# A change to a kernel

A Trainium2 kernel in raw Bass. Each change is traced through the code before it is run; then its result is given, and at the end why.

## The inputs

From the reference program:

~~~python
D_MODEL = 1024
BATCH = 1
SEQ = 256
DEPTH = 2
RMS_EPS = 1e-6
GLA_HEADS = 4
GLA_KEY_DIM = 64
GLA_VALUE_DIM = 128
GLA_GATE_RANK = 16
GLA_GATE_NORMALIZER = 16.0
GLA_CHUNK = 64
LRU_WIDTH = 512
LRU_BLOCKS = 8
LRU_CONV_WIDTH = 4
LRU_C = 8.0
DIL_PATTERNS = ((128, 1), (512, 4), (2048, 16))
N_PATTERNS = 3
DIL_HEADS = 4
DIL_HEAD_DIM = 128
ATTN_BLOCK = 128
ROPE_THETA = 500000.0
ROPE_DIMS = DIL_HEAD_DIM // 4
N_BRANCHES = 3
BRANCH_WIDTH = 512
N_EXPERTS = 16
N_GROUPS = 4
EXPERTS_PER_GROUP = N_EXPERTS // N_GROUPS
TOPK_GROUPS = 1
TOP_K = 2
EXPERT_FF = 512
MOE_BLOCK = 256
IN_SPLITS = (GLA_HEADS * GLA_KEY_DIM, GLA_HEADS * GLA_KEY_DIM, GLA_HEADS * GLA_VALUE_DIM,
             GLA_HEADS * GLA_VALUE_DIM, GLA_GATE_RANK, LRU_WIDTH, LRU_WIDTH,
             3 * N_PATTERNS * DIL_HEADS * DIL_HEAD_DIM, N_BRANCHES * D_MODEL)
IN_COLS = sum(IN_SPLITS)
kernel_name = 'hybrid_gla_rglru_dilated_moe'
~~~

The reference program's inputs, by name, type and shape:

~~~text
x: float32 [1, 256, 1024]
positions: int32 [1, 256]
norm1_gain: float32 [2, 1024]
w_in: float32 [2, 1024, 10256]
gla_gate_up: float32 [2, 16, 256]
gla_gate_bias: float32 [2, 256]
gla_out_gain: float32 [2, 128]
lru_conv_w: float32 [2, 4, 512]
lru_conv_b: float32 [2, 512]
lru_w_a: float32 [2, 8, 64, 64]
lru_b_a: float32 [2, 512]
lru_w_x: float32 [2, 8, 64, 64]
lru_b_x: float32 [2, 512]
lru_lambda: float32 [2, 512]
q_norm_gain: float32 [2, 128]
k_norm_gain: float32 [2, 128]
w_branch: float32 [2, 3, 512, 1024]
w_out: float32 [2, 1024, 1024]
norm2_gain: float32 [2, 1024]
router_w: float32 [1024, 16]
router_b: float32 [16]
w_gate: float32 [2, 16, 1024, 512]
w_up: float32 [2, 16, 1024, 512]
w_down: float32 [2, 16, 512, 1024]
~~~

## The kernel

This version passes the check below. Parts that the changes do not touch are left out, as marked.

~~~python
from contextlib import ExitStack
import numpy as np
import concourse.bass as bass
from concourse import mybir
F32 = mybir.dt.float32
F32R = mybir.dt.float32r
I32 = mybir.dt.int32
ALU = mybir.AluOpType
ACT = mybir.ActivationFunctionType
AX = mybir.AxisListType
P = 128
D = 1024
T = 256
NT = T // P
DC = D // P
DEPTH = 2
# ... lines 17 to 20 left out
WC = W // P
# ... lines 22 to 27 left out
NE, NG, FF = 16, 4, 512
FC = FF // P
CAP = 64
PAIRS = NE // 2
NPASS = T // CAP
UNIT = 4096
BLK = 1024
RING = 9
MIX_RING = 3
BASE = 1
C_QK, C_VA, C_OG, C_LOW = 0, 512, 1024, 1536
C_XB = C_LOW + RANK
C_YB = C_XB + W
# ... lines 41 to 45 left out
MIXER_UNITS = ([("in", C_VA), ("in", C_QK), ("in", C_XB), ("in", C_YB), ("in", C_OG)]
               + [("in", C_Q + 512 * p) for p in range(NPAT)]
               + [("in", C_K + 512 * p) for p in range(NPAT)]
               + [("in", C_V + 512 * p) for p in range(NPAT)]
               + [("in", C_G), ("branch", 0), ("in", C_G + 512),
# ... lines 51 to 61 stand in the diff
             ("g", 2, 0), ("g", 2, 1), ("p", 2, 0), ("p", 2, 1))
J_OUT = J_G + len(GATE_JOBS)
J_NORM2 = J_OUT + NT
JOBS = J_NORM2 + NT
STEPS = NH * NT
PIECES = 4
PIECE = UNIT // PIECES
# ... lines 69 to 84 left out
    out, at = {}, 0
# ... lines 86 to 90 left out
CONST, NCONST = columns([
# ... lines 92 to 94 left out
NFIRST = CONST["eps"][1]
PAR, NPAR = columns([
# ... lines 97 to 99 left out
def build(nc, x, positions, const, par, gain1, gain2, w_mix, w_gate, w_up, w_down, out):
    with ExitStack() as ctx:
        def sb(name, shape, dt=F32):
            return ctx.enter_context(nc.sbuf_tensor(name, shape, dt))
# ... lines 104 to 110 left out
        def sem(name):
            return ctx.enter_context(nc.semaphore(name))
        ring = sb("ring", [P, MIX_RING, UNIT])
# ... lines 114 to 120 stand in the diff
        with nc.sbuf_tensor("below_sel", [P, 2 * BLK], F32), nc.sbuf_tensor("sel", [P, NT, 4 * CAP], F32R) as sel, \
                nc.sbuf_tensor("below_selT", [P, 2 * BLK], F32), nc.sbuf_tensor("selT", [P, 2, T], F32R) as selT, \
                nc.sbuf_tensor("below_ys", [P, BLK], F32), nc.sbuf_tensor("ys_hi", [P, D], F32R) as ys_hi, \
                nc.sbuf_tensor("ys_lo", [P, D], F32R) as ys_lo:
            pass
        arena = sb("arena", [P, 16 * BLK])
        with nc.sbuf_tensor("hn_hi", [P, NT, D], F32R) as hn_hi:
# ... lines 128 to 130 left out
        with nc.sbuf_tensor("hT_hi", [P, DC, T], F32R) as hT_hi, nc.sbuf_tensor("hT_lo", [P, DC, T], F32R) as hT_lo:
            pass
        ring_odd = sb("ring_odd", [P, UNIT])
        xs = sb("xs", [P, NT, D])
        cst = sb("cst", [P, NCONST])
        prm = sb("prm", [P, NPAR])
        g2 = sb("g2", [P, DC])
        rwg = sb("rwg", [P, DC, LOW])
        member = sb("member", [P, NT * NE], F32R)
        before_r = sb("before_r", [P, P], F32R)
        ones_r = sb("ones_r", [P, P], F32R)
# ... lines 142 to 148 stand in the diff
        M0 = ctx.enter_context(nc.psum_tensor("M0", [P, 1024], F32))
        M1 = ctx.enter_context(nc.psum_tensor("M1", [P, 1024], F32))
        def c(name):
            a, b = CONST[name]
            return cst[:, a:b]
# ... lines 154 to 156 left out
        def blk(i, n=1, off=0, width=None):
            a = i * BLK + off
            return arena[:, a:a + (width or n * BLK)]
        def h0(a, b):
            return hn[:, a:b]
# ... lines 162 to 174 stand in the diff
        xn = blk(1, 2).rearrange("p (t d) -> p t d", t=NT)
        rope_tmp = blk(8, width=4 * P).rearrange("p (i r) -> p i r", i=4)
        qk_raw = [blk(u) for u in range(2 * NPAT)]
        xc, gate_r, tanh_y, gate_i = blk(3), blk(4), blk(5), blk(6)
# ... lines 179 to 196 left out
        xgT = blk(0, 2).rearrange("p (c s) -> p c s", c=DC)
        selw = blk(2, off=512, width=512).rearrange("p (t s) -> p t s", t=NT)
        silu_g = blk(3, width=FF)
        hs = blk(3, off=FF, width=FF)
        hTs = blk(4, width=FC * P)
# ... lines 202 to 214 left out
        total_pairs = small[0:1, 68:69]
        npass = small[0:1, 69:70]
# ... lines 217 to 222 stand in the diff
        gain1_in = sem("gain1_in")
        par_in, gain2_in = sem("par_in"), sem("gain2_in")
        setup_step, setup_act, rope_ready = sem("setup_step"), sem("setup_act"), sem("rope_ready")
        pairs_known = sem("pairs_known")
# ... lines 227 to 233 left out
        taken = [Signal(f"taken{i}", JOBS // 2, BASE) for i in range(2)]
# ... lines 235 to 259 left out
        logit_ps, rt_max, rt_exp = Signal("logit_ps", 1), Signal("rt_max", 1), Signal("rt_exp", 1)
        member_ready, rank_ps, count_ps = (Signal(n, 1) for n in ("member_ready", "rank_ps", "count_ps"))
# ... lines 262 to 285 stand in the diff
                return flat.rearrange("p (c n) -> p c n", n=512)
            return flat if kind == "out" or at in TIME_MAJOR else flat.rearrange("p (c n) -> p c n", c=DC)
        def source(i):
            _, k, n = PLAN[i]
            if MIXER_UNITS[k][0] == "branch":
# ... lines 291 to 301 left out
        def _(sp):
            x_tiles = x.rearrange("b (t p) d -> p (b t) d", p=P)
            sp.dma_start(xs[:, 0, :], x_tiles[:, 0, :]).then_inc(x_in[0], 16)
# ... lines 305 to 411 stand in the diff
                sp.dma_start(out.rearrange("b (t p) d -> p (b t) d", p=P)[:, t, :], xs[:, t, :]).then_inc(x_out, 16)
            sp.wait_ge(x_out, 16 * NT)
            sp.wait_ge(par_in, 16 * DEPTH)
            sp.wait_ge(gain1_in, 16 * DEPTH)
            sp.wait_ge(gain2_in, 16 * DEPTH)
# ... lines 417 to 424 stand in the diff
                    mm(M0[:, 768:768 + P], ident, ident, start=True, stop=True)
            start = 0
            for l in range(DEPTH):
                def taken_wait(j):
                    pe.wait_ge(taken[j % 2].sem, taken[j % 2].at(l, j // 2 + 1))
                def open_slot(j):
                    pe.wait_ge(taken[j % 2].sem, taken[j % 2].at(l, j // 2))
# ... lines 432 to 532 left out
                def lru_gates(name, dst):
                    wv = q(name).rearrange("p (c n) -> p c n", c=WC)
# ... lines 535 to 570 left out
                def gla_out(n):
# ... lines 572 to 576 left out
                    units = [(hh, g, t) for hh in range(2) for g in range(2) for t in range(NT)]
# ... lines 578 to 597 left out
                def att_transposes(u):
                    dst = (M0, M1)[u % 2]
# ... lines 600 to 721 left out
                mm(M1[:, NE:2 * NE], ones_r[:, :], member[:, 0:NE], start=False, stop=True,
                   skip_group_check=True).then_inc(rank_ps.sem, 1)
                mm(M1[:, 512:512 + NE], ones_r[:, :], member[:, 0:NE], start=True, stop=False, skip_group_check=True)
                mm(M1[:, 512:512 + NE], ones_r[:, :], member[:, NE:2 * NE], start=False, stop=True,
                   skip_group_check=True).then_inc(count_ps.sem, 1)
                stay_busy(3)
                G0, G1 = slotp
                def gather(quad, r, first=False):
                    bank = (r + 1) % 2
                    if r >= 2:
                        pe.wait_ge(xg_sb, 4 * quad + (r - 1))
                    for c2 in range(2):
                        cc = 2 * r + c2
                        o = G0[:, bank * 512 + c2 * 256:bank * 512 + (c2 + 1) * 256]
                        for t in range(NT):
                            for k, part in enumerate((hn_hi, hn_lo)):
                                if first and r in (0, 2) and c2 == 0 and t == k == 1:
                                    pe.wait_ge(hn_lo_ready.sem, hn_lo_ready.at(l, NT + r // 2))
# ... lines 740 to 826 stand in the diff
            A = nc.scalar.activation
            act.dma_start(pos_i[:, :], positions.rearrange("b (t p) -> p (b t)", p=P),
# ... lines 829 to 831 left out
            for l in range(DEPTH):
                high_parts = [0]
                def split_ahead(j, n):
                    for i in range(high_parts[0], min(last_piece(j) + n + 1, len(PLAN))):
                        _, k, _ = PLAN[i]
                        slot = k % MIX_RING
# ... lines 838 to 844 stand in the diff
                                act.wait_ge(job_done.sem, job_done.at(l, PLAN[before][0] + 1))
# ... lines 846 to 855 left out
                def norm_stats(n, t):
                    A(blk(3 + t), xs[:, t, :], ACT.Square, accum_out=ss[:, t:t + 1]).then_inc(rms_sq.sem, 1)
                    act.wait_ge(rms_sq.sem, rms_sq.at(l, NT * n + t + 1))
                    A(sd[:, t:t + 1], ss[:, t:t + 1], ACT.Sqrt, bias=eps, scale=1.0 / D).then_inc(rms_sd.sem, 1)
# ... lines 860 to 864 left out
                for t in range(NT):
                    if l == 0:
                        act.wait_ge(x_in[t], 16)
                    else:
                        act.wait_ge(x_add[t], start + BASE)
# ... lines 870 to 876 left out
                act.wait_ge(par_in, 16 * l + 16)
# ... lines 878 to 880 left out
                A(va, o[:, :], ACT.Copy).then_inc(taken[J_VA % 2].sem, 1)
                act.wait_ge(low_ps.sem, low_ps.at(l, 1))
                A(h0(0, T), M0[:, 512:512 + T], ACT.Copy).then_inc(low_sb.sem, 1)
# ... lines 884 to 886 left out
                A(qk_ch[:, 512:1024], o[:, 512:1024], ACT.Copy).then_inc(taken[J_QK % 2].sem, 1)
# ... lines 888 to 901 left out
                A(xpad[:, :, TAPS - 1:], o[:, :].rearrange("p (c t) -> p c t", c=WC), ACT.Copy)\
                    .then_inc(taken[0].sem, 1)
                split_ahead(J_XB, PIECES)
                o = done(J_YB)
                A(br[1], o[:, :], ACT.Gelu_apprx_tanh).then_inc(taken[1].sem, 1)
# ... lines 907 to 980 left out
                for u in range(6):
# ... lines 982 to 985 left out
                    elif j < J_G:
# ... lines 987 to 989 left out
                        A(v_att[u - 2], o[:, :], ACT.Copy).then_inc(taken[j % 2].sem, 1)
                        split_ahead(j, PIECES)
                    for n in ((), (0, 1), (2,), (3,), (4,), (5,))[u]:
                        act.wait_ge(attT_ps.sem, attT_ps.at(l, n + 1))
                        A(qk_raw[n], (M0, M1)[n % 2][:, :], ACT.Copy).then_inc(attT_sb.sem, 1)
# ... lines 995 to 1001 left out
                for i in range(len(GATE_JOBS)):
# ... lines 1003 to 1017 left out
                    if 0 <= s < STEPS:
# ... lines 1019 to 1022 left out
                        A(probT[:, 0:wide], M1[:, 0:wide], ACT.Copy).then_inc(probT_sb.sem, 1)
                    if kind == "p":
                        split_ahead(j, PIECES)
                    if kind == "g":
# ... lines 1027 to 1029 left out
                        if n == 1:
                            before = J_G + GATE_JOBS.index(("p", 0, half))
                            act.wait_ge(taken[before % 2].sem, taken[before % 2].at(l, before // 2 + 1))
                        if n == 2:
                            act.wait_ge(merged_ready.sem, merged_ready.at(l, half + 1))
                        A(sig[half], o[:, :], ACT.Sigmoid).then_inc(taken[j % 2].sem, 1)
# ... lines 1036 to 1047 left out
                def high_part(t):
                    act.wait_ge(rinv_ready.sem, rinv_ready.at(l, t + 1))
                    A(hn_hi[:, t, :], xs[:, t, :], ACT.Copy, scale=rinv[:, t:t + 1]).then_inc(hn_hi_ready.sem, 1)
# ... lines 1051 to 1054 left out
                act.wait_ge(taken[0].sem, taken[0].at(l, J_OUT // 2 + 1))
# ... lines 1056 to 1058 left out
                act.wait_ge(taken[1].sem, taken[1].at(l, J_OUT // 2 + 1))
# ... lines 1060 to 1063 left out
                act.wait_ge(rt_max.sem, rt_max.at(l, 1))
                A(rt(2), rt(1), ACT.Exp).then_inc(rt_exp.sem, 1)
# ... lines 1066 to 1074 stand in the diff
                    act.wait_ge(selT_sb, it // 2 + 1)
# ... lines 1076 to 1082 stand in the diff
                            .then_inc(y_hi_ready, 1)
                for n in range(PAIRS - 2):
                    pair(start + n, n % 2)
                with act.Fori(start + PAIRS - 2, end, 2) as it:
                    pair(it, 0)
# ... lines 1088 to 1090 left out
        def _(dve):
            v = nc.vector
            setup = [0]
            def first(ins):
# ... lines 1095 to 1108 left out
            for bits in (8, 8, 8, 24):
                scale = 2.0 ** (bits - 1 - np.floor(np.log2(abs(rest))))
                part = np.rint(rest * scale) / scale
# ... lines 1112 to 1118 left out
            v.tensor_scalar(cosb[:, :, :], cosb[:, :, :], float(np.pi / 2), None, ALU.add).then_inc(setup_act, 1)
            start = 0
            for l in range(DEPTH):
# ... lines 1122 to 1129 left out
                def take_done(j):
                    dve.wait_ge(taken[j % 2].sem, taken[j % 2].at(l, j // 2 + 1))
# ... lines 1132 to 1147 left out
                for t in range(NT):
                    inverse_rms(0, t)
                    if t == 0:
                        dve.wait_ge(gain1_in, 16 * l + 16)
# ... lines 1152 to 1155 left out
                for t in range(NT):
                    dve.wait_ge(hT_hi_ready.sem, hT_hi_ready.at(l, t + 1))
                    s = slice(t * P, (t + 1) * P)
                    v.tensor_tensor(hT_lo[:, :, s], slotp[t][:, :].rearrange("p (c t) -> p c t", c=DC), hT_hi[:, :, s],
                                    ALU.subtract).then_inc(taken[t].sem, 1)
# ... lines 1161 to 1363 left out
                    v.tensor_copy(before_r[:, :], c("before")).then_inc(zero_one_ready, 1)
# ... lines 1365 to 1387 left out
                def router_part(t):
                    dve.wait_ge(parts_ps.sem, parts_ps.at(l, t + 1))
                    v.tensor_copy(lparts[t], M0[:, t * 512:t * 512 + P]).then_inc(parts_sb.sem, 1)
# ... lines 1391 to 1444 left out
                ins = v.tensor_tensor(gsel.rearrange("p (t g) -> p t g", t=NT), key, per_tile(red[4], NG), ALU.is_equal)
# ... lines 1446 to 1454 left out
                v.tensor_reduce(red[5], e16(3), AX.X, ALU.add).then_inc(chosen_sum.sem, 1)
                dve.wait_ge(rank_ps.sem, rank_ps.at(l, 1))
                link(v.scalar_tensor_tensor(out=rank2, in0=M1[:, 0:NT * NE].rearrange("p (t e) -> p e t", t=NT),
                                            scalar=1.0, in1=memb.rearrange("p t e -> p e t"),
                                            op0=ALU.add, op1=ALU.mult))
                hot = sel[:, :, :].rearrange("p t (e s) -> p t e s", e=4)
                def choose(e, base):
                    v.tensor_tensor(hot, c("iota")[:, bass.ds(base, CAP)].unsqueeze(1).unsqueeze(1)
                                    .broadcast_to((P, NT, 4, CAP)),
# ... lines 1464 to 1470 stand in the diff
                def select(it, e=None):
                    base = 0
                    if e is None:
                        e = it // 2 % (PAIRS // 2) * 4
                        base = nc.s_assert_within((it - start) // PAIRS * CAP, 0, T,
                                                  skip_runtime_bounds_check_because="npass is at most T / CAP")
                    choose(e, base)
                    weigh(it, e)
                def take_gather(quad, r):
                    dve.wait_ge(xg_ps, 4 * quad + r + 1)
                    bank = (r + 1) % 2
                    v.tensor_tensor(xgT[:, 2 * r:2 * r + 2, :],
                                    slotp[0][:, bank * 512:(bank + 1) * 512].rearrange("p (c s) -> p c s", c=2),
                                    g2[:, 2 * r:2 * r + 2].unsqueeze(2).broadcast_to((P, 2, 4 * CAP)), ALU.mult)\
                        .then_inc(xg_sb, 1)
# ... lines 1486 to 1492 left out
                for r in range(1, 4):
                    take_gather(start // 2, r)
                weigh(start, 0)
                dve.wait_ge(count_ps.sem, count_ps.at(l, 1))
                link(v.tensor_reduce(mxc, M1[0:1, 512:512 + NE], AX.X, ALU.max))
                link(v.tensor_scalar(cmp4, c("caps")[0:1, :], mxc, None, ALU.is_lt))
# ... lines 1499 to 1531 stand in the diff
                        dve.wait_ge(y_hi_ready, 2 * it + half + 1)
# ... lines 1533 to 1553 stand in the diff
    k = np.zeros((P, NCONST), np.float32)
    def put(name, value):
# ... lines 1556 to 1616 left out
        for u, (kind, at) in enumerate(MIXER_UNITS):
# ... lines 1618 to 1643 left out
~~~

## The check

Each version is built for the chip and then run in the instruction-level simulator with its race detector on. The run must end, and the outputs must be finite and agree with the reference within bounds. A version can fail by a data race, a semaphore race, a deadlock, NaN or inf, wrong values, a read of memory that it has not written, or a refusal by the build. The simulator fills memory that was never written with NaN and refuses most reads of bytes that still belong to an earlier tile.

## Change 1, to the kernel above

~~~diff
--- before.py
+++ after.py
@@ -51,11 +51,12 @@
                   ("in", C_G + 1024), ("branch", 1), ("in", C_G + 1536),
                   ("in", C_G + 2048), ("in", C_G + 2560), ("branch", 2),
                   ("out", 0), ("out", 1)])
-MIX_USES = [len(MIXER_UNITS[s::MIX_RING]) if s < MIX_RING else 0 for s in range(RING)]
+MIX_USES = [len(MIXER_UNITS[s::MIX_RING]) for s in range(MIX_RING)]
 MIX_USES[0] -= 1
-GATE, UP, DOWN = (0, 1), (2, 3), (4, 5)
-EARLY, EARLY_ODD, LATE = (0, 1, 2), (6, 7, 8), (3, 4, 5)
-EXPERT_SLOTS = ((GATE, UP), ((6, 7), (8, 3)))
+STAGES = 3
+COUPLES = 2 * STAGES * PAIRS
+USED_BASE, LOADED_BASE = 12, 32
+RING0, RING1, RING2 = 5, 1, 4
 J_NORM1, J_VA, J_QK, J_XB, J_YB, J_OG, J_Q, J_K, J_V, J_G = 0, 2, 3, 4, 5, 6, 7, 10, 13, 16
 GATE_JOBS = (("g", 0, 0), ("p", 0, 0), ("g", 0, 1), ("p", 0, 1),
              ("g", 1, 0), ("p", 1, 0), ("g", 1, 1), ("p", 1, 1),
@@ -114,7 +115,7 @@
         with nc.sbuf_tensor("w_hi", [P, PIECES, PIECE], F32R) as w_hi, \
                 nc.sbuf_tensor("w_lo", [P, PIECES, PIECE], F32R) as w_lo:
             pass
-        ring_down = sb("ring_down", [P, len(DOWN), UNIT])
+        ring_down = sb("ring_down", [P, 2, UNIT])
         with nc.sbuf_tensor("br_hi", [P, 2, BLK], F32R) as br_hi, nc.sbuf_tensor("br_lo", [P, 2, BLK], F32R) as br_lo:
             pass
         ring_up = sb("ring_up", [P, UNIT])
@@ -142,7 +143,7 @@
         cosb = sb("cosb", [P, NT, ROPE])
         sinb = sb("sinb", [P, NT, ROPE])
         small = sb("small", [P, 96])
-        pairs_end = sb("pairs_end", [1, 2], I32)
+        pairs_end = sb("pairs_end", [1, 1], I32)
         pos_i = sb("pos_i", [P, NT], I32)
         turn_f = sb("turn_f", [P, NT * ROPE])
         slotp = [ctx.enter_context(nc.psum_tensor(f"slot{i}", [P, 1024], F32)) for i in range(2)]
@@ -162,13 +163,8 @@
         ident, ones = c("ident"), c("ones")
         eps, one = c("eps"), c("one")
         def slot_mem(slot):
-            if slot in EARLY_ODD[:2]:
-                return blk(8 + 4 * EARLY_ODD.index(slot), 4)
-            if slot == EARLY_ODD[2]:
-                return ring_odd[:, :]
-            if slot == UP[1]:
-                return ring_up[:, :]
-            return ring_down[:, DOWN.index(slot), :] if slot in DOWN else ring[:, slot, :]
+            return (blk(8, 4), ring[:, 1, :], blk(12, 4), ring_up[:, :], ring[:, 2, :], ring[:, 0, :],
+                    ring_down[:, 0, :], ring_down[:, 1, :], ring_odd[:, :])[slot]
         hT = blk(0, 2).rearrange("p (c t) -> p c t", c=DC)
         lparts = [blk(2, off=P * t, width=P) for t in range(NT)]
         gain_b = blk(0)
@@ -217,6 +213,7 @@
         cmp4 = small[0:1, 70:74]
         mxc = small[0:1, 74:75]
         loaded = [sem(f"loaded{s}") for s in range(RING)]
+        mix_loaded = [sem(f"mix_loaded{s}") for s in range(MIX_RING)]
         consts_in, more_consts_in, pos_in, x_out = sem("consts_in"), sem("more_consts_in"), sem("pos_in"), sem("x_out")
         x_in = [sem(f"x_in{t}") for t in range(NT)]
         quarter = [sem(f"quarter{n}") for n in range(PIECES)]
@@ -262,24 +259,29 @@
         chosen_sum = Signal("chosen_sum", 1)
         hn_hi_ready, hn_lo_ready = Signal("hn_hi_ready", NT), Signal("hn_lo_ready", NT + 1)
         sel_ready, sel_hot, xg_ps, xg_sb = sem("sel_ready"), sem("sel_hot"), sem("xg_ps"), sem("xg_sb")
-        gate_ps, gu_ps, silu_ready, h_ready = sem("gate_ps"), sem("gu_ps"), sem("silu_ready"), sem("h_ready")
+        half_used, silu_ready, h_ready = sem("half_used"), sem("silu_ready"), sem("h_ready")
         hT_ps, hT_sb, selT_ps, selT_sb = sem("hT_ps"), sem("hT_sb"), sem("selT_ps"), sem("selT_sb")
-        y_half, y_ps, y_hi_ready, y_lo_ready = sem("y_half"), sem("y_ps"), sem("y_hi_ready"), sem("y_lo_ready")
+        y_half, y_hi_ready, y_lo_ready = sem("y_half"), sem("y_hi_ready"), sem("y_lo_ready")
         mix_ps = sem("mix_ps")
         x_add = [sem(f"x_add{t}") for t in range(NT)]
-        slot_done = (gate_ps, gate_ps, gu_ps, gu_ps, y_ps, y_ps, gate_ps, gate_ps, gu_ps)
         block = ctx.enter_context(nc.Block())
         settled = sem("settled")
         def settle(eng):
             eng.sem_inc(settled, 1)
-        def arrivals(slot, l, start, k):
-            return 16 * (l * MIX_USES[slot] + k - (slot == 0)) + start * (8 if slot in EARLY else 16)
-        def expert_arrivals(slot, l, it):
-            if slot in EARLY:
-                return 16 * (l + 1) * MIX_USES[slot] + 8 * it + 16
-            if slot in EARLY_ODD:
-                return 8 * it + 8
-            return 16 * (l + 1) * MIX_USES[slot] + 16 * (it + 1)
+        def arrivals(slot, l, k):
+            return 16 * (l * MIX_USES[slot] + k - (slot == 0))
+        def gate_done(it):
+            return 6 * it + 2 + USED_BASE
+        def up_done(it):
+            return 6 * it + 4 + USED_BASE
+        def pair_done(it):
+            return 6 * it + 6 + USED_BASE
+        def couple_loaded(l, start, q):
+            slot = q % RING
+            return (16 * start - 32 * l + LOADED_BASE if slot < 3 else 8 * start + 16 * l) + 16 * (q // RING + 1)
+        def couple_loaded_late(l, it, c):
+            slot = c % RING
+            return 16 * it - 32 * l - 16 + 16 * (c // RING) + LOADED_BASE if slot < 3 else 8 * it + 16 * l + 32
         def in_layout(i, flat):
             kind, at = MIXER_UNITS[PLAN[i][1]]
             if kind == "branch":
@@ -305,107 +307,90 @@
             sp.dma_start(cst[:, 0:NFIRST], const[:, 0:NFIRST]).then_inc(consts_in, 16)
             for t in range(1, NT):
                 sp.dma_start(xs[:, t, :], x_tiles[:, t, :]).then_inc(x_in[t], 16)
+            def mixer_unit(l, k):
+                slot = k % MIX_RING
+                dst = ring[:, slot, :]
+                if k == 0:
+                    for n in range(PIECES):
+                        sp.dma_start(dst[:, n * PIECE:(n + 1) * PIECE], w_mix[l, 0, :, n * PIECE:(n + 1) * PIECE])\
+                            .then_inc(quarter[n], 16)
+                    return
+                sp.dma_start(dst, w_mix[l, k]).then_inc(mix_loaded[slot], 16)
+            def first_gain(l):
+                sp.dma_start(gain_b, gain1[l]).then_inc(gain1_in, 16)
+            first_gain(0)
+            mixer_unit(0, 0)
+            sp.dma_start(prm[:, :], par[0]).then_inc(par_in, 16)
+            mixer_unit(0, 1)
+            sp.dma_start(cst[:, NFIRST:], const[:, NFIRST:]).then_inc(more_consts_in, 16)
+            mixer_unit(0, 2)
             start = 0
             for l in range(DEPTH):
                 def unit_used(k):
                     sp.wait_ge(lo_ready.sem, lo_ready.at(l, unit_pieces(k)))
-                def first_gain():
-                    sp.wait_ge(gu_ps, start + BASE)
+                sp.wait_ge(x_add[NT - 1], start + BASE)
+                settle(sp)
+                sp.dma_start(g2[:, :], gain2[l]).then_inc(gain2_in, 16)
+                for k in range(MIX_RING, len(MIXER_UNITS)):
+                    unit_used(k - MIX_RING)
                     settle(sp)
-                    sp.dma_start(gain_b, gain1[l]).then_inc(gain1_in, 16)
-                def mixer_unit(k):
-                    slot = k % MIX_RING
-                    if k < MIX_RING:
-                        sp.wait_ge(slot_done[slot], start + BASE)
-                    else:
-                        unit_used(k - MIX_RING)
-                    settle(sp)
-                    dst = ring[:, slot, :]
-                    if k == 0:
-                        if l == 0:
-                            first_gain()
-                        for n in range(PIECES):
-                            sp.dma_start(dst[:, n * PIECE:(n + 1) * PIECE], w_mix[l, 0, :, n * PIECE:(n + 1) * PIECE])\
-                                .then_inc(quarter[n], 16)
-                            if l and n == 0:
-                                first_gain()
-                        return
-                    sp.dma_start(dst, w_mix[l, k]).then_inc(loaded[slot], 16)
-                for k in range(len(MIXER_UNITS)):
-                    mixer_unit(k)
-                    if k == 0 and l == 0:
-                        sp.dma_start(prm[:, :], par[0]).then_inc(par_in, 16)
-                    if k == 1 and l == 0:
-                        sp.dma_start(cst[:, NFIRST:], const[:, NFIRST:]).then_inc(more_consts_in, 16)
-                    if k == MIX_RING - 1:
-                        sp.wait_ge(x_add[NT - 1], start + BASE)
-                        settle(sp)
-                        sp.dma_start(g2[:, :], gain2[l]).then_inc(gain2_in, 16)
-                def expert_weights(slot, it):
-                    w = (w_gate, w_up, w_down, w_gate, w_up)[slot // 2]
-                    e = 2 * (it % PAIRS) + slot % 2
-                    src = w[l:l + 1, bass.ds(e, 1)].rearrange("o e p n -> p (o e n)")
-                    sp.dma_start(slot_mem(slot), src).then_inc(loaded[slot], 16)
+                    mixer_unit(l, k)
+                def couple(slot, e, stage, half):
+                    w = (w_gate, w_up, w_down)[stage]
+                    src = w[l:l + 1, bass.ds(e, 2), :, half * UNIT // 2:(half + 1) * UNIT // 2]
+                    sp.dma_start(slot_mem(slot).rearrange("p (e n) -> p e n", e=2),
+                                 src.rearrange("o e p n -> p (o e) n")).then_inc(loaded[slot], 16)
+                def main_couple(q):
+                    couple(q % RING, 2 * (q // 6), q % 6 // 2, q % 2)
                 units = range(len(MIXER_UNITS) - MIX_RING, len(MIXER_UNITS))
                 sp.wait_ge(br_lo_ready.sem, br_lo_ready.at(l, 3))
                 sp.wait_ge(ao_sb.sem, ao_sb.at(l, STEPS))
                 settle(sp)
-                expert_weights(EARLY_ODD[0], start + 1)
-                for k in units[:1]:
-                    unit_used(k)
-                    settle(sp)
-                    expert_weights(k % MIX_RING, start)
+                main_couple(0)
+                unit_used(units[0])
+                settle(sp)
+                main_couple(1)
                 sp.wait_ge(mg_lo_ready.sem, mg_lo_ready.at(l, 2))
                 settle(sp)
-                expert_weights(EARLY_ODD[1], start + 1)
+                main_couple(2)
                 sp.wait_ge(job_done.sem, job_done.at(l, J_OUT))
                 settle(sp)
-                expert_weights(UP[1], start)
-                for k in units[1:]:
-                    unit_used(k)
+                main_couple(3)
+                for n in (1, 2):
+                    unit_used(units[n])
                     settle(sp)
-                    expert_weights(k % MIX_RING, start)
+                    main_couple(3 + n)
                 sp.wait_ge(job_done.sem, job_done.at(l, J_OUT + NT))
                 settle(sp)
-                for slot in DOWN:
-                    expert_weights(slot, start)
-                expert_weights(EARLY_ODD[2], start + 1)
-                def refill(slots, it):
-                    for slot in slots:
-                        sp.wait_ge(slot_done[slot], it + BASE)
-                        settle(sp)
-                        expert_weights(slot, it)
-                def refill_early(slots, it):
-                    for slot in slots:
-                        sp.wait_ge(slot_done[slot], it - 1 + BASE)
-                        settle(sp)
-                        expert_weights(slot, it)
-                def pair(it, early_next):
-                    refill(LATE[:1], it)
-                    refill_early(early_next[:1], it + 1)
-                    refill(LATE[1:], it)
-                    refill_early(early_next[1:], it + 1)
-                refill_early(EARLY, start + 2)
-                refill(LATE, start + 1)
-                for n in range(2, PAIRS - 2, 2):
-                    pair(start + n, EARLY_ODD)
-                    pair(start + n + 1, EARLY)
-                pair(start + PAIRS - 2, EARLY_ODD)
-                refill(LATE, start + PAIRS - 1)
+                for q in range(6, RING):
+                    main_couple(q)
+                for q in range(RING, COUPLES):
+                    sp.wait_ge(half_used, 6 * start + q - RING + 1 + USED_BASE)
+                    settle(sp)
+                    main_couple(q)
                 sp.wait_ge(job_done.sem, job_done.at(l, JOBS))
                 settle(sp)
                 sp.wait_ge(pairs_known, l + 1)
                 if l + 1 < DEPTH:
                     sp.dma_start(prm[:, :], par[l + 1]).then_inc(par_in, 16)
                 settle(sp)
-                end = sp.value_load(pairs_end[0:1, 0:1], min_val=0, max_val=DEPTH * NPASS * PAIRS)
+                end = sp.value_load(pairs_end[0:1, 0:1], min_val=PAIRS * (l + 1), max_val=DEPTH * NPASS * PAIRS)
                 with sp.If(end > start + PAIRS):
                     with sp.Fori(start + PAIRS, end, 2) as it:
-                        refill_early(EARLY, it)
-                        refill(LATE, it)
-                        refill_early(EARLY_ODD, it + 1)
-                        refill(LATE, it + 1)
+                        for c in range(12):
+                            sp.wait_ge(half_used, 6 * it + max(c - RING + 1, 0) + USED_BASE)
+                            settle(sp)
+                            couple(c % RING, it // 2 % (PAIRS // 2) * 4 + c // 6 * 2, c % 6 // 2, c % 2)
                 start = end
+                if l + 1 < DEPTH:
+                    for k, slot in ((0, RING0), (2, RING2), (1, RING1)):
+                        if k == 1:
+                            sp.wait_ge(half_used, up_done(end - 1))
+                            settle(sp)
+                            first_gain(l + 1)
+                        sp.wait_ge(half_used, 6 * end - 12 + (slot + 1 if slot >= 3 else slot + RING + 1) + USED_BASE)
+                        settle(sp)
+                        mixer_unit(l + 1, k)
             for t in range(NT):
                 sp.wait_ge(x_add[t], start + BASE)
                 settle(sp)
@@ -417,8 +402,11 @@
         @block.tensor
         def _(pe):
             mm = nc.tensor.matmul
-            for s in (taken[0].sem, taken[1].sem, *x_add, gate_ps, gu_ps, y_ps, mix_ps):
+            for s in (taken[0].sem, taken[1].sem, *x_add, mix_ps):
                 pe.sem_inc(s, BASE)
+            pe.sem_inc(half_used, USED_BASE)
+            for s in loaded[0:3]:
+                pe.sem_inc(s, LOADED_BASE)
             pe.wait_ge(consts_in, 16)
             def keep_busy(n):
                 for _ in range(n):
@@ -740,87 +728,94 @@
                                 last = mm(o, part[:, t, cc * P:(cc + 1) * P], sel[:, t, :],
                                           start=t == k == 0, stop=t == NT - 1 and k == 1)
                     last.then_inc(xg_ps, 1)
-                def expert_loaded(slot, it):
-                    pe.wait_ge(loaded[slot], expert_arrivals(slot, l, it))
-                def mix(n, odd, quads):
-                    pe.wait_ge(y_lo_ready, 2 * n)
-                    pe.wait_ge(selT_sb, quads)
+                def mix(n, odd, quads, t):
+                    if t == 0:
+                        pe.wait_ge(y_lo_ready, 2 * n)
+                        pe.wait_ge(selT_sb, quads)
                     pe.wait_ge(x_add[1], n)
-                    for t in range(NT):
-                        o = (G1, M1)[t]
-                        for half in range(2):
-                            for k, part in enumerate((ys_hi, ys_lo)):
-                                last = mm(o[:, half * 512:(half + 1) * 512], selT[:, odd, t * P:(t + 1) * P],
-                                          part[:, half * 512:(half + 1) * 512], start=k == 0, stop=k == 1)
-                        last.then_inc(mix_ps, 1)
+                    o = (G1, M1)[t]
+                    for half in range(2):
+                        for k, part in enumerate((ys_hi, ys_lo)):
+                            last = mm(o[:, half * 512:(half + 1) * 512], selT[:, odd, t * P:(t + 1) * P],
+                                      part[:, half * 512:(half + 1) * 512], start=k == 0, stop=k == 1)
+                    last.then_inc(mix_ps, 1)
                 pe.wait_ge(hn_lo_ready.sem, hn_lo_ready.at(l, 1))
-                pe.wait_ge(sel_hot, start // 2 + 1)
+                pe.wait_ge(sel_hot, start // 2 + 1 + l)
                 for r in range(4):
                     gather(start // 2, r, first=True)
-                def next_pairs():
-                    pe.wait_ge(pairs_known, l + 1)
-                    settle(pe)
-                    last_two = pe.value_load(pairs_end[0:1, 1:2], min_val=0, max_val=DEPTH * NPASS * PAIRS)
-                    return last_two, pe.value_load(pairs_end[0:1, 0:1], min_val=0, max_val=DEPTH * NPASS * PAIRS)
-                def pair(it, odd, first=False, final=False):
-                    for stage, slots in enumerate(EXPERT_SLOTS[odd]):
-                        for cc in range(DC):
-                            if stage == 0 and cc % 4 == 0:
-                                pe.wait_ge(xg_sb, it // 2 * 4 + cc // 2 + 2)
-                            for i in range(2):
-                                if cc == 0:
-                                    expert_loaded(slots[i], it)
-                                wv = slot_mem(slots[i]).rearrange("p (c n) -> p c n", c=DC)
-                                at = (2 * odd + i) * CAP
-                                last = mm(M0[i * CAP:(i + 1) * CAP, stage * FF:(stage + 1) * FF],
-                                          xgT[:, cc, at:at + CAP], wv[:, cc, :],
-                                          start=cc == 0, stop=cc == DC - 1)
-                        last.then_inc((gate_ps, gu_ps)[stage], 1)
-                    if not first:
-                        mix(it, 1 - odd, it // 2 + odd)
-                    pe.wait_ge(h_ready, it + 1)
-                    for f in range(FC):
-                        last = nc.tensor.transpose(G0[:, f * P:(f + 1) * P], hs[:, f * P:(f + 1) * P], ident)
-                    last.then_inc(hT_ps, 1)
-                    if not odd:
-                        pe.wait_ge(sel_ready, it // 2 + 1)
+                def weights(c, q, it, late):
+                    slot = c % RING if late else q % RING
+                    pe.wait_ge(loaded[slot], couple_loaded_late(l, it, c) if late else couple_loaded(l, start, q))
+                    return slot_mem(slot).rearrange("p (e n) -> p e n", e=2)
+                def pair(it, odd, n=None, first=False):
+                    late = n is None
+                    it0 = it - odd if late else None
+                    for stage in range(2):
+                        for h in range(2):
+                            idx = 2 * stage + h
+                            wv = weights(6 * odd + idx, None if late else 6 * n + idx, it0, late)
+                            for cc in range(4 * h, 4 * h + 4):
+                                if stage == 0 and cc % 4 == 0:
+                                    pe.wait_ge(xg_sb, it // 2 * 4 + cc // 2 + 2)
+                                for i in range(2):
+                                    at = (2 * odd + i) * CAP
+                                    last = mm(M0[i * CAP:(i + 1) * CAP, stage * FF:(stage + 1) * FF],
+                                              xgT[:, cc, at:at + CAP], wv[:, i, cc % 4 * FF:(cc % 4 + 1) * FF],
+                                              start=cc == 0, stop=cc == DC - 1)
+                            last.then_inc(half_used, 1)
+                    def choice_transposes():
+                        pe.wait_ge(sel_ready, it // 2 + 1 + l)
                         for i in range(2):
                             for t in range(NT):
                                 last = nc.tensor.transpose(G0[:, 512 + i * T + t * P:512 + i * T + (t + 1) * P],
                                                            selw[:, t, i * P:(i + 1) * P], ident)
                         last.then_inc(selT_ps, 1)
-                    elif not final:
-                        pe.wait_ge(sel_hot, it // 2 + 2)
-                        pe.wait_ge(selT_sb, it // 2 + 1)
-                        gather(it // 2 + 1, 0)
-                        pe.wait_ge(hT_sb, it + 1)
-                        gather(it // 2 + 1, 1)
+                    if first:
+                        choice_transposes()
+                    else:
+                        mix(it, 1 - odd, it // 2 + odd, 0)
+                    pe.wait_ge(h_ready, it + 1)
+                    for f in range(FC):
+                        last = nc.tensor.transpose(G0[:, f * P:(f + 1) * P], hs[:, f * P:(f + 1) * P], ident)
+                    last.then_inc(hT_ps, 1)
+                    if not first:
+                        mix(it, 1 - odd, it // 2 + odd, 1)
+                        if not odd:
+                            choice_transposes()
                     pe.wait_ge(hT_sb, it + 1)
                     pe.wait_ge(x_add[0], it + BASE)
-                    for half in range(2):
-                        for f in range(FC):
-                            for i in range(2):
-                                if half == 0 and f == 0:
-                                    expert_loaded(DOWN[i], it)
-                                wv = slot_mem(DOWN[i]).rearrange("p (c n) -> p c n", c=FC)
-                                last = mm(G1[i * CAP:(i + 1) * CAP, half * 512:(half + 1) * 512],
-                                          hTs[:, f * P + i * CAP:f * P + (i + 1) * CAP],
-                                          wv[:, f, half * 512:(half + 1) * 512], start=f == 0, stop=f == FC - 1)
-                        last.then_inc((y_half, y_ps)[half], 1)
-                    if odd and not final:
-                        gather(it // 2 + 1, 2)
-                        gather(it // 2 + 1, 3)
-                pair(start, 0, first=True)
-                pair(start + 1, 1)
-                pair(start + 2, 0)
-                pair(start + 3, 1)
-                last_two, end = next_pairs()
-                with pe.Fori(start + 4, last_two, 2) as it:
+                    for part in range(2):
+                        wv = weights(6 * odd + 4 + part, None if late else 6 * n + 4 + part, it0, late)
+                        for half in range(2):
+                            for f in range(2 * part, 2 * part + 2):
+                                for i in range(2):
+                                    at = f % 2 * D + half * 512
+                                    last = mm(G1[i * CAP:(i + 1) * CAP, half * 512:(half + 1) * 512],
+                                              hTs[:, f * P + i * CAP:f * P + (i + 1) * CAP],
+                                              wv[:, i, at:at + 512], start=f == 0, stop=f == FC - 1,
+                                              skip_group_check=True)
+                            if half == 1:
+                                last.then_inc(half_used, 1)
+                            elif part == 1:
+                                last.then_inc(y_half, 1)
+                for n in range(PAIRS - 2):
+                    if n % 2 == 0 and n:
+                        pe.wait_ge(sel_hot, (start + n) // 2 + 1 + l)
+                        for r in range(4):
+                            gather((start + n) // 2, r)
+                    pair(start + n, n % 2, n, first=n == 0)
+                    if n == PAIRS - 4:
+                        pe.wait_ge(pairs_known, l + 1)
+                        settle(pe)
+                        end = pe.value_load(pairs_end[0:1, 0:1], min_val=PAIRS * (l + 1), max_val=DEPTH * NPASS * PAIRS)
+                with pe.Fori(start + PAIRS - 2, end, 2) as it:
+                    pe.wait_ge(sel_hot, it // 2 + 1 + l)
+                    for r in range(4):
+                        gather(it // 2, r)
                     pair(it, 0)
                     pair(it + 1, 1)
-                pair(last_two, 0)
-                pair(last_two + 1, 1, final=True)
-                mix(last_two + 2, 1, last_two // 2 + 1)
+                for t in range(NT):
+                    mix(end, 1, end // 2, t)
                 start = end
         @block.scalar
         def _(act):
@@ -838,7 +833,7 @@
                         if k == 0:
                             act.wait_ge(quarter[i], 16 * (l + 1))
                         elif all(PLAN[b][1] != k for b in range(i)):
-                            act.wait_ge(loaded[slot], arrivals(slot, l, start, k // MIX_RING + 1))
+                            act.wait_ge(mix_loaded[slot], arrivals(slot, l, k // MIX_RING + 1))
                         if i >= PIECES:
                             before = i - PIECES
                             if before == last_piece(PLAN[before][0]):
@@ -1066,9 +1061,9 @@
                 A(small[:, 93:94], eps, ACT.Silu)
                 act.wait_ge(pairs_known, l + 1)
                 settle(act)
-                end = act.value_load(pairs_end[0:1, 0:1], min_val=0, max_val=DEPTH * NPASS * PAIRS)
+                end = act.value_load(pairs_end[0:1, 0:1], min_val=PAIRS * (l + 1), max_val=DEPTH * NPASS * PAIRS)
                 def pair(it, odd):
-                    act.wait_ge(gate_ps, it + 1 + BASE)
+                    act.wait_ge(half_used, gate_done(it))
                     A(silu_g, M0[:, 0:FF], ACT.Silu).then_inc(silu_ready, 1)
                     act.wait_ge(hT_ps, it + 1)
                     A(hTs, slotp[0][:, 0:FC * P], ACT.Copy).then_inc(hT_sb, 1)
@@ -1076,7 +1071,7 @@
                     for half in range(2):
                         s = slice(half * 512, (half + 1) * 512)
                         if half:
-                            act.wait_ge(y_ps, it + 1 + BASE)
+                            act.wait_ge(half_used, pair_done(it))
                         else:
                             act.wait_ge(y_half, it + 1)
                         A(ys_hi[:, s], slotp[1][:, s], ACT.Copy, scale=gslot[:, odd:odd + 1])\
@@ -1464,7 +1459,7 @@
                                     rank2[:, bass.ds(e, 4), :].rearrange("p e t -> p t e").unsqueeze(3)
                                     .broadcast_to((P, NT, 4, CAP)), ALU.is_equal).then_inc(sel_hot, 1)
                 def weigh(it, e):
-                    dve.wait_ge(sel_hot, it // 2 + 1)
+                    dve.wait_ge(sel_hot, it // 2 + 1 + l)
                     v.tensor_tensor(selw.rearrange("p t (e s) -> p t e s", e=4), hot,
                                     gw2[:, bass.ds(e, 4), :].rearrange("p e t -> p t e").unsqueeze(3)
                                     .broadcast_to((P, NT, 4, CAP)), ALU.mult).then_inc(sel_ready, 1)
@@ -1499,33 +1494,27 @@
                 link(v.tensor_reduce(npass, cmp4, AX.X, ALU.add))
                 link(v.scalar_tensor_tensor(out=total_pairs, in0=npass, scalar=float(PAIRS), in1=total_pairs,
                                             op0=ALU.mult, op1=ALU.add))
-                v.tensor_scalar(pairs_end[0:1, 1:2], total_pairs, -2.0, None, ALU.add)
                 v.tensor_copy(pairs_end[0:1, 0:1], total_pairs).then_inc(pairs_known, 1)
                 dve.wait_ge(pairs_known, l + 1)
                 settle(dve)
-                last_two = dve.value_load(pairs_end[0:1, 1:2], min_val=0, max_val=DEPTH * NPASS * PAIRS)
-                end = dve.value_load(pairs_end[0:1, 0:1], min_val=0, max_val=DEPTH * NPASS * PAIRS)
-                def add_mix(n):
-                    for t in range(NT):
-                        dve.wait_ge(mix_ps, NT * n + t)
-                        v.tensor_tensor(xs[:, t, :], xs[:, t, :], (slotp[1], M1)[t][:, :], ALU.add)\
-                            .then_inc(x_add[t], 1)
-                def pair(it, odd, first=False, final=False, n=None):
+                end = dve.value_load(pairs_end[0:1, 0:1], min_val=PAIRS * (l + 1), max_val=DEPTH * NPASS * PAIRS)
+                def add_mix(n, t):
+                    dve.wait_ge(mix_ps, NT * n + t)
+                    v.tensor_tensor(xs[:, t, :], xs[:, t, :], (slotp[1], M1)[t][:, :], ALU.add)\
+                        .then_inc(x_add[t], 1)
+                def pair(it, odd, n=None, first=False):
                     dve.wait_ge(silu_ready, it + 1)
-                    dve.wait_ge(gu_ps, it + 1 + BASE)
+                    dve.wait_ge(half_used, up_done(it))
                     v.tensor_tensor(hs, silu_g, M0[:, FF:2 * FF], ALU.mult).then_inc(h_ready, 1)
                     if not first:
-                        add_mix(it)
+                        for t in range(NT):
+                            add_mix(it, t)
                     if not odd:
                         dve.wait_ge(selT_ps, it // 2 + 1)
                         wT = slotp[0][:, 512:1024].rearrange("p (i t) -> p i t", i=2)
                         v.tensor_scalar(selT[:, :, :], wT, 0.0, None, ALU.is_gt)
                         v.tensor_reduce(gslot, wT, AX.X, ALU.add).then_inc(selT_sb, 1)
-                        if not final:
-                            select(it + 2, 2 * n + 4) if n is not None else select(it + 2)
-                    elif not final:
-                        for r in (0, 1):
-                            take_gather(it // 2 + 1, r)
+                        select(it + 2) if n is None else select(it + 2, 2 * n + 4)
                     dve.wait_ge(selT_sb, it // 2 + 1)
                     for half in range(2):
                         s = slice(half * 512, (half + 1) * 512)
@@ -1533,21 +1522,20 @@
                         v.scalar_tensor_tensor(out=ys_lo[:, s], in0=slotp[1][:, s], scalar=gslot[:, odd:odd + 1],
                                                in1=ys_hi[:, s], op0=ALU.mult, op1=ALU.subtract)\
                             .then_inc(y_lo_ready, 1)
-                    if odd and not final:
-                        for r in (2, 3):
-                            take_gather(it // 2 + 1, r)
-                pair(start, 0, first=True, n=0)
-                pair(start + 1, 1, n=1)
-                pair(start + 2, 0, n=2)
-                pair(start + 3, 1, n=3)
-                with dve.Fori(start + 4, last_two, 2) as it:
+                for n in range(PAIRS - 2):
+                    if n % 2 == 0 and n:
+                        for r in range(4):
+                            take_gather((start + n) // 2, r)
+                    pair(start + n, n % 2, n, first=n == 0)
+                with dve.Fori(start + PAIRS - 2, end, 2) as it:
+                    for r in range(4):
+                        take_gather(it // 2, r)
                     pair(it, 0)
                     pair(it + 1, 1)
-                pair(last_two, 0, final=True)
-                pair(last_two + 1, 1, final=True)
                 if l + 1 < DEPTH:
                     first_low(l + 1)
-                add_mix(last_two + 2)
+                for t in range(NT):
+                    add_mix(end, t)
                 start = end
                 assert step[0] == dve_step.per, step[0]
 def constants(router_w, router_b):
~~~

### Trace

1. Hunks in order.
- Constants: `MIX_USES` over 3 slots, `COUPLES = 48`, `USED_BASE = 12`, `LOADED_BASE = 32`, ring aliases 5, 1, 4.
- Buffers: `ring_down` same size, `pairs_end` one column, `slot_mem` a nine-entry table.
- Semaphores: `mix_loaded` added; `gate_ps`, `gu_ps`, `y_ps` become `half_used`; new arrival formulas.
- Sync queue: mixer units 0 to 2 move to the end of the previous layer; expert weights travel as half-matrix couples of two experts.
- PE: initial increments, `mix` split by `t`, new `weights`, whole gathers before each even pair, the loop runs to `end`.
- ACT: waits renamed. DVE: `+ l` on selection counts, `add_mix(n, t)`, selection in every even pair.

2. Layout. For gate and up, couple half h holds 2048 columns per expert, thus `cc` 4h to 4h+3. PE reads `wv[:, i, cc % 4 * FF:...]`, with h covering exactly those `cc`. For down, part 0 holds f = 0, 1 at D columns each; `at = f % 2 * D + half * 512` reaches at most 1536+512 = 2048. Both fit. `main_couple(q)` picks expert 2*(q//6), stage q%6//2, half q%2, which matches index `6 * n + idx`.

3. Counting `half_used`. Gate gives 2, up 2, down 2 (the `half == 1` matmul of each part), so 6 per pair over base 12. `gate_done`, `up_done` and `pair_done` are 2, 4 and 6 above 6*it+12. A refill q waits 6*start+q-8+12, the completion of couple q-9, the last user of its slot. For q=9 that is 13 at start 0: couple 0 only. Closed.

4. Counting `loaded`. The 48 main couples put 6 in each of slots 0 to 2 (96) and 5 in each other slot (80). A late trip adds 32 and 16. A layer with n = end-start gives 96+16(n-8) = 16n-32 and 80+8(n-8) = 8n+16, exactly the prefixes `16 * start - 32 * l` and `8 * start + 16 * l`. PE enters the late form at it = start+6, where main couples 36 to 47 sit. For c=0, main says prefix+16*5, late says 16*6-16 = 80. For c=9, 96 in both. For c=3, main 80, late 48+32 = 80. They agree.

5. Late refills: can a load overtake a reader? At c=0 to 8 the wait is 6*it+12, everything before the trip. At c=9 it is one more, couple 0 of this trip. Slots 0 to 2 are safe at both uses. Two transfers on one `loaded` are never in flight together, since the second needs PE to have consumed the first.

6. Is the PE increment of 32 on `loaded[0:3]` a hazard? The Trainium skill (DMA page) tells authors to have a DMA semaphore at 0 at its first DMA use, and these stand at 32. The order is fixed: the first couple is issued after `job_done`/`lo_ready`/`ao_sb` style waits whose chains pass through PE work behind that increment. The arithmetic includes 32 everywhere. Whether a checker enforces the zero rule is not visible, so this stays a risk. In layer 1 the late form is 16*it-16 for c<3; it is at least 14, so the value is positive.

7. First loads. The list has 25 mixer units, so the last three, 22, 23, 24, occupy ring 1, 2, 0. Couple 1 goes to ring 1 after unit 22, couple 4 to ring 2 after 23, couple 5 to ring 0 after 24. Couples 0 and 2 take `blk(8, 4)` and `blk(12, 4)` behind the waits that formerly guarded these same blocks. Couple 3 takes `ring_up` after `J_OUT`; 6 to 8 take down and odd after `J_OUT + NT`. Closed.

8. Next-layer mixer loads. Slot 5's final use is c=5, count 6*end-12+6; slot 4's +5; slot 1's is c=10, +11. The wait expression gives 6, 5, 11 over base. `first_gain` writes `blk(0)`, under `xgT`, after `up_done(end - 1)`, the last reader. `MIX_USES` is 8, 8, 8; unit 3 expects 16*(2-1) = 16 on `mix_loaded[0]`, which is its first increment there. Closed.

9. Selection counts. Each layer now makes one initial choice plus one per even pair: n/2+1. Layer 1 thus starts l=1 ahead, matched by `it // 2 + 1 + l`. The extra choice after the last even pair writes `sel` and `selw`: the last gather was consumed by `take_gather`, and the transposes by `selT_ps`. Its base reaches T if four passes are needed. The width of `iota` is left out; the assert already admitted T. For two passes or fewer the base is at most 128.

10. `xgT` and G0. PE gathers for it=start+2 after pair start+1. Bank 1 last held the choice transposes, whose DVE read is covered by `selT_sb` in `mix`; bank 0 held hT, covered by `hT_sb`. r=2 and r=3 wait `xg_sb` 4*quad+1 and +2, the reads of the same banks. DVE writes `xgT` after those gathers, hence after PE's last up matmul. At h=1 PE waits 4*quad+4, so the following transposes overwrite nothing unread in either bank.

11. `mix`. n=1, t=0 takes `mix_ps` to 2, t=1 to 3, the values `NT * n + t` requires. `y_lo_ready` 2n frees G1, since DVE's last half follows ACT's. `x_add[1] >= n` frees M1. DVE adds both halves before touching `selT`. PE order is mix 0, hidden transposes, mix 1, choice transposes; DVE order is hs, add 0, add 1, selT. No cycle forms. Down waits `x_add[0] >= it + 1`, supplied by add 0.

12. Down accumulation interleaves halves, which are separate banks; experts use partitions 0 to 63 and 64 to 127, separate quadrants. By the PSUM page of the Trainium skill, `first_mm` clears only its bank and quadrants, so no group loses bits. `y_half` fires at part 1, half 0, when f=3 is in; ACT reads bank 0 while PE writes bank 1. ACT's write to `ys_hi` follows both mixes in PE order, as matmuls complete in program order.

13. Ends of layer. PE ends with `mix(end, 1, end // 2, t)`, needing `selT_sb` end/2, met. `first_low` precedes the adds on DVE but its data arrive through `half_used` waits and ACT, not through `x_add`. `w_hi`/`w_lo` over `ring_down` are rewritten only after ACT or DVE passed `pair_done`. `pairs_end` is read by the sync queue before the mixer loads of the next layer, so the next write follows. The removed subtraction carried no `link`, so the `dve_step.per` count is unchanged.

14. Forecast. Every count and reuse on the page closes. The riskiest new access is the mixer load into ring 1 under the late couples, closed by the wait `slot + RING + 1`, the count of couple 10. The remaining doubts are the non-zero base on DMA semaphores and the unseen width of `iota`. A pass is expected.

Verdict before the run: it passes the check (chance of passing: 77 in 100).

### Result

The version passed the check. It also gave the right result on a Trainium2 chip.

## Why change 1 passed

A near version failed with a data race:

~~~text
RaceCondition: Single-core race (core 0)
WRITE(selT) without proper synchronization with prior op READ(selT) which is PE instruction #1951, but this WRITE is only synchronized with PE instructions through #1947.
Prior Instruction I-3044 :  PE Matmult out=[dt.float32@M1_set+512:[[1024, 128], [1, 512]]] in=[dt.float32r@ys_lo_set+512:[[1024, 128], [1, 512]], dt.float32r@selT_set+384:[[512, 128], [1, 128]]] start_tensor_calc=False stop_tensor_calc=True tile_size=(128, 128) tile_position=(0, 0)  update:S[mix_ps]++1
[cut]
~~~

From that version to this one:

~~~diff
--- before.py
+++ after.py
@@ -779,8 +779,8 @@
                         last = nc.tensor.transpose(G0[:, f * P:(f + 1) * P], hs[:, f * P:(f + 1) * P], ident)
                     last.then_inc(hT_ps, 1)
-                    if not odd and not first:
-                        choice_transposes()
                     if not first:
                         mix(it, 1 - odd, it // 2 + odd, 1)
+                        if not odd:
+                            choice_transposes()
                     pe.wait_ge(hT_sb, it + 1)
                     pe.wait_ge(x_add[0], it + BASE)
@@ -1508,5 +1508,6 @@
                     v.tensor_tensor(hs, silu_g, M0[:, FF:2 * FF], ALU.mult).then_inc(h_ready, 1)
                     if not first:
-                        add_mix(it, 0)
+                        for t in range(NT):
+                            add_mix(it, t)
                     if not odd:
                         dve.wait_ge(selT_ps, it // 2 + 1)
@@ -1514,7 +1515,4 @@
                         v.tensor_scalar(selT[:, :, :], wT, 0.0, None, ALU.is_gt)
                         v.tensor_reduce(gslot, wT, AX.X, ALU.add).then_inc(selT_sb, 1)
-                    if not first:
-                        add_mix(it, 1)
-                    if not odd:
                         select(it + 2) if n is None else select(it + 2, 2 * n + 4)
                     dve.wait_ge(selT_sb, it // 2 + 1)
~~~

The place most easily broken is the reuse of `selT`. In an even pair PE still reads the odd half with `mix(it, 1 - odd, it // 2 + odd, 1)`, and DVE then rewrites all of `selT`.

Two orders protect it. PE issues `choice_transposes()` after that mix, and its last transpose increments `selT_ps`. The Trainium skill says matmuls complete in program order, so the wait `dve.wait_ge(selT_ps, it // 2 + 1)` covers the reads. DVE also runs `add_mix(it, t)` for both `t` before the write, and its `mix_ps` wait at `t` = 1 needs the second mix.

The near version had neither. It transposed before the second mix and ran `add_mix(it, 1)` after writing `selT`. Its message names a `selT` write synchronised with PE only through #1947, while #1951 reads `selT_set+384`. That is 1*256 + 128, the odd half at `t` = 1, and it carries the `mix_ps` increment: the second mix. The rule comes from the code and the message. The near version on a chip was not run.

The other counts also agree: `half_used` rises 6 per pair, and late `loaded` waits meet the main ones at `start + 6` (80, 96, 80).

The trace in hindsight. The forecast was right. Step 11 decided it, with PE order "mix 1, choice transposes" and DVE adding both halves "before touching `selT`". It states the protecting order but asks only about a cycle, and step 14 names the ring 1 load as riskiest instead.

Recounted: `half_used` 13 for q = 9, 25 mixer units, 6, 5 and 11 over base, `mix_ps` 2 and 3.

Step 13 rests on left-out lines for `first_low` and the `w_hi`/`w_lo` rewrite, and step 9 leaves the width of `iota` open. The runs settle step 6's doubt for this case: the non-zero base on `loaded` was accepted and gave the right result on the chip. Whether four passes stay in bounds is not shown by any printed run.

To carry over. When a block that one engine reads is split into parts and other work is moved between them, check that what guards the next overwrite of the shared operand covers the last compute instruction of the last part, for instance by a wait on its increment or on that of a later compute instruction of that engine.
